# A change to a kernel

A Trainium2 kernel in Tile. Each change is traced through the code before it is run; then its result is given, and at the end why.

## The inputs

From the reference program:

~~~python
D_MODEL = 1024
BATCH = 1
SEQ = 1024
DEPTH = 1
GRID_W = 64
CTX_LEN = 256
A_HEADS = 4
A_DK = 128
A_DV = 128
A_KW = A_HEADS * A_DK
A_VW = A_HEADS * A_DV
A_CHUNK = 16
B_WIDTH = 1024
B_HEADDIM = 64
B_HEADS = B_WIDTH // B_HEADDIM
B_GROUPS = 4
B_HPG = B_HEADS // B_GROUPS
B_STATE = 128
B_CONV = 5
B_CONV_CH = B_WIDTH + 2 * B_GROUPS * B_STATE
B_CHUNK = 128
IN_SIZES = (A_KW, A_KW, A_KW, A_VW, A_VW, B_WIDTH, B_CONV_CH, B_HEADS, B_HEADS, D_MODEL, D_MODEL)
IN_COLS = sum(IN_SIZES)
IN_SPLITS = tuple(int(s) for s in np.cumsum(IN_SIZES)[:-1])
DN_ALPHA = (2 * DEPTH) ** 0.25
DN_BETA = (8 * DEPTH) ** -0.25
LN_EPS = 1e-5
RMS_EPS = 1e-6
F_FLOOR = 1e-30
kernel_name = "hybrid_hgrn2_ssd_prefix_dit"
_first_inputs = setup_inputs
_narrow_inputs = setup_inputs
~~~

The reference program's inputs, by name, type and shape:

~~~text
x: float32 [1, 1024, 1024]
c: float32 [1, 1024]
ctx: float32 [1, 256, 1024]
c_ctx: float32 [1024]
w_mod: float32 [1, 1024, 3072]
b_mod: float32 [1, 3072]
w_in: float32 [1, 1024, 7712]
a_lb_logits: float32 [2, 1, 512]
a_norm_w: float32 [1, 128]
b_conv_w: float32 [1, 5, 2048]
b_conv_b: float32 [1, 2048]
b_dt_bias: float32 [1, 2, 16]
b_a_log: float32 [1, 2, 16]
b_d: float32 [1, 16]
b_norm_w: float32 [1, 1024]
w_proj_a: float32 [1, 512, 1024]
w_proj_b: float32 [1, 1024, 1024]
w_out: float32 [1, 1024, 1024]
ln_g: float32 [1, 1024]
ln_b: float32 [1, 1024]
~~~

## The kernel

This version passes the check below. Parts that the changes do not touch are left out, as marked.

~~~python
import numpy as np
import concourse.bass as bass
from concourse import mybir
P = 128
D = 1024
KT = D // P
L = 1024
LC = 256
NT = L // P
NTC = LC // P
NTA = NT + NTC
ROW = 64
DN_ALPHA = 2.0 ** 0.25
LN_EPS = 1e-5
RMS_EPS = 1e-6
F_FLOOR = 1e-30
AH = 4
BH = 16
BG = 4
HPG = 4
O_Q, O_FF, O_FB, O_I, O_G, O_Z, O_X, O_DT, O_GA, O_GB = (
    0, 512, 1024, 1536, 2048, 2560, 3584, 5632, 5664, 6688)
LEVELS = (1, 2, 4, 8, 16, 32, 64)
AHEAD = 600
AHEAD = 600
AHEAD = 600
F32 = mybir.dt.float32
F32R = mybir.dt.float32r
U8 = mybir.dt.uint8
AF = mybir.ActivationFunctionType
ALU = mybir.AluOpType
PSUM = bass.MemoryType.PSUM
DRAM = bass.MemoryType.DRAM
C_ID, C_LE, C_GE, C_ONE, C_SEL, C_TOT = 0, 128, 256, 384, 512, 576
def constants():
    r = np.arange(P)
    cols = [np.eye(P), r[:, None] <= r[None, :], r[:, None] >= r[None, :], np.ones((P, P)),
            np.tile(np.eye(NT).reshape(1, -1), (P, 1))]
    x = r[:, None] ^ r[None, :]
    masks = [(x >= h) & (x < 2 * h) for h in LEVELS]
    return (np.concatenate([np.asarray(a, np.float32) for a in cols], axis=1),
            np.concatenate(masks, axis=1).astype(np.float32))
def sub(t, base, dims):
    return bass.AP(t.tensor, t.offset + base, [list(t.ap[0])] + [list(d) for d in dims])
def hybrid(tc, x, c, ctx, c_ctx, w_mod, b_mod, w_in, lb_logits, a_norm_w, conv_w, conv_b, dt_bias,
           a_log, b_d, b_norm_w, w_pa, w_pb, w_o, ln_g, ln_b, consts, masks, out):
    from contextlib import ExitStack
    nc = tc.nc
    V, S, T, G = nc.vector, nc.scalar, nc.tensor, nc.gpsimd
    x2, ctx2 = x[0], ctx[0]
    w_in3 = w_in[0].rearrange("(k p) c -> p k c", p=P)
# ... lines 52 to 55 left out
    def pool(st, name, bufs=1, **kw):
        return st.enter_context(tc.tile_pool(name=name, bufs=bufs, **kw))
    with root:
        cp = pool(root, "const")
        wp = pool(root, "wstream", 2)
# ... lines 61 to 63 left out
        def pj(name):
            return ps.tile([P, 512], F32, tag="pj", bufs=3, name=name)
        def sc(name):
            return ps.tile([P, 512], F32, tag="sc", bufs=5, name=name)
        def h4(name, dtype=F32, shape=(P, L)):
            return hp.tile(list(shape), dtype, tag="h4", bufs=20, name=name)
        def ahead(n=AHEAD):
            return tc.high_priority(offset=n)
        cst = cp.tile([P, C_TOT], F32, name="cst")
        nc.sync.dma_start(cst, consts)
        ident = cst[:, C_ID:C_ID + P]
        m_le = cst[:, C_LE:C_LE + P]
        m_ge = cst[:, C_GE:C_GE + P]
        ones = cst[:, C_ONE:C_ONE + P]
        sel = lambda i: cst[:, C_SEL + i * NT:C_SEL + (i + 1) * NT]
        epsr = cp.tile([P, 1], F32, name="epsr")
        V.memset(epsr, RMS_EPS)
        epsl = cp.tile([P, 1], F32, name="epsl")
        V.memset(epsl, LN_EPS)
        ya_d = dp.tile([AH * P, L], F32, name="ya_d")
        yb_d = dp.tile([D, L], F32, name="yb_d")
        ga_d = dp.tile([D, L], F32, name="ga_d")
        gb_d = dp.tile([D, L], F32, name="gb_d")
        cum_d = dp.tile([2, BH, L], F32, name="cum_d")
        ecum_d = dp.tile([2, BH, L], F32, name="ecum_d")
        def split(raw, hi, lo):
            S.copy(hi, raw)
            V.tensor_tensor(lo, raw, hi, ALU.subtract)
        def load_w(src, kn, n, name):
            with ahead():
                raw = wp.tile([P, kn, n], F32, tag="wr", name=name + "r")
                hi = wp.tile([P, kn, n], F32R, tag="wh", name=name + "h")
                lo = wp.tile([P, kn, n], F32R, tag="wl", name=name + "l")
                nc.sync.dma_start(raw, src)
                split(raw, hi, lo)
            return hi, lo
        def mm3(dst, pairs, first=True, last=True):
            n = len(pairs)
            for i, ((ah, al), (bh, bl)) in enumerate(pairs):
                T.matmul(dst, ah, bh, start=(first and i == 0), stop=False)
                T.matmul(dst, al, bh, start=False, stop=False)
                T.matmul(dst, ah, bl, start=False, stop=(last and i == n - 1))
# ... lines 106 to 108 left out
        parts_l = [(0, 512), (512, 512)]
        parts_a = parts_l + [(L, LC)]
        def hsl(k, t0, n):
            if t0 < L:
                return hh[k][:, t0:t0 + n], hl[k][:, t0:t0 + n]
            return hc[k // 4][:, k % 4, :], hc[2 + k // 4][:, k % 4, :]
        def w_col(col, name):
            return load_w(w_in3[:, :, col:col + P], KT, P, name)
        def proj(col, parts, name, w=None):
            hi, lo = w or w_col(col, name)
            for t0, n in parts:
                acc = pj(f"{name}_{t0}")
                mm3(acc[:, :n], [((hi[:, k, :], lo[:, k, :]), hsl(k, t0, n)) for k in range(KT)])
                yield t0, n, acc[:, :n]
        with ExitStack() as st:
            sp = pool(st, "stage")
            nrow = 73
            rows = sp.tile([P, P], F32, name="rows")
# ... lines 127 to 134 left out
            rows2 = sp.tile([P, P], F32, name="rows2")
            S.dma_start(rows2[:80, :], conv_w[0].rearrange("t (b p) -> (t b) p", p=P))
            bd8 = sp.tile([8, 2], F32, name="bd8")
            S.dma_start(bd8, b_d[0].rearrange("(j i) -> j i", i=2))
            bdr = sp.tile([8, 2, 64], F32, name="bdr")
            V.tensor_copy(bdr, bd8[:].unsqueeze(2).broadcast_to([8, 2, 64]))
            wms, xs = {}, {}
            def load_mod(k):
                wms[k] = sp.tile([P, KT, 2, P], F32, tag="wm", bufs=3, name=f"wm{k}")
                for s_ in range(2):
                    nc.sync.dma_start(wms[k][:, :, s_, :], w_mod3[:, :, s_, k * P:(k + 1) * P])
            def load_x(src, i, n):
                for j in range(n):
                    xt = sp.tile([P, D], F32, name=f"xt{i + j}")
                    r = (i + j) % NT
                    nc.sync.dma_start(xt, src[r * P:(r + 1) * P, :])
                    xs[i + j] = xt
            load_mod(0)
            load_x(x2, 0, 4)
            w_ff = w_col(O_FF, "f00")
            load_mod(1)
            w_fb = w_col(O_FB, "f10")
            load_x(x2, 4, 4)
            load_mod(2)
            load_x(ctx2, 8, 2)
            par = cp.tile([P, 176], F32, name="par")
            tp = sc("tp")
            T.transpose(tp[:, :nrow], rows[:nrow, :], ident[:nrow, :nrow])
# ... lines 163 to 172 left out
            cact = cp.tile([P, 16], F32, name="cact")
# ... lines 174 to 177 left out
            modc = cp.tile([P, 2, KT, 2], F32, name="modc")
            for k in range(KT):
# ... lines 180 to 185 left out
                mrow = sp.tile([2, 256], F32, tag="mrow", bufs=2, name=f"mrow{k}")
# ... lines 187 to 192 left out
                for t0, n in parts_a:
# ... lines 194 to 197 left out
                    hm = sp.tile([P, 512], F32, tag="hm", bufs=3, name=f"hm{t0}_{k}")
# ... lines 199 to 206 left out
            sm = sp.tile([P, 8], F32, name="sm")
            mx = sp.tile([P, 8], F32, name="mx")
            lbc = cp.tile([P, 8], F32, name="lbc")
            oml = cp.tile([P, 8], F32, name="oml")
# ... lines 211 to 221 left out
        NQ = 2 * NTA * BH
        DT = tp_.tile([P, 2, NTA, BH], F32, name="DT")
        NCU = tp_.tile([P, 2, NTA, BH], F32, name="NCU")
        WU = tp_.tile([P, 2, NTA, BH], F32, name="WU")
        DEC = tp_.tile([P, 2, NTA, BH], F32, name="DEC")
        gst = ExitStack()
        gp = pool(gst, "gla")
        mk8 = gp.tile([P, len(LEVELS) * P], U8, name="mk8")
        mk = gp.tile([P, L], F32, tag="KX", bufs=2, name="mk")[:, :len(LEVELS) * P]
        nc.sync.dma_start(mk, masks)
        V.tensor_copy(mk8, mk)
        NA = NTA * P
        def gt(tag, bufs, shape, name):
            return gp.tile([P] + list(shape), F32, tag=tag, bufs=bufs, name=name)
        def a_proj(h, pre=None):
            u = {}
            Tt = gt("T", 2, [2, NA], f"T{h}")
            for d, o in ((0, O_FF), (1, O_FB)):
                if pre is None:
                    gen = proj(o + h * P, parts_a, f"f{d}{h}")
                else:
                    gen = [(t0, n, pre[1][d, t0][:, :n]) for t0, n in parts_l]
                    gen += list(proj(0, parts_a[2:], f"f{d}{h}", w=pre[0][d]))
                for t0, n, acc in gen:
                    with ahead():
                        S.activation(Tt[:, d, t0:t0 + n], acc, AF.Sigmoid)
                V.tensor_scalar(Tt[:, d, :], Tt[:, d, :], oml[:, d * 4 + h:d * 4 + h + 1],
                                lbc[:, d * 4 + h:d * 4 + h + 1], ALU.mult, ALU.add)
            u["T"] = Tt
            vt = gt("vt", 2, [NTA, P], f"vt{h}")
            for t0, n, acc in proj(O_I + h * P, parts_a, f"i{h}"):
                with ahead():
                    iT = gt("kt", 3, [512], f"iT{h}_{t0}")
                    S.copy(iT[:, :n], acc)
                tv = sc(f"tv{h}_{t0}")
                for i in range(n // P):
                    T.transpose(tv[:, i * P:(i + 1) * P], iT[:, i * P:(i + 1) * P], ident)
                S.copy(vt[:, t0 // P:(t0 + n) // P, :], tv[:, :n].rearrange("p (a b) -> p a b", b=P))
            u["v"] = vt
            q = gt("q", 2, [L], f"q{h}")
            for t0, n, acc in proj(O_Q + h * P, parts_l, f"q{h}"):
                with ahead():
                    S.copy(q[:, t0:t0 + n], acc)
            u["q"] = q
            return u
        def a_gate(h):
            gs = gt("ky", 2, [L], f"gs{h}")
            for t0, n, acc in proj(O_G + h * P, parts_l, f"g{h}"):
                with ahead():
                    S.activation(gs[:, t0:t0 + n], acc, AF.Silu)
            return gs
        def a_scan(h, u):
            Tt, vt, q = u["T"], u["v"], u["q"]
            K = gt("K", 1, [2, NA], f"K{h}")
            S.activation(K, Tt, AF.Identity, scale=-1.0, bias=1.0)
            V.tensor_scalar(Tt, Tt, F_FLOOR, None, ALU.max)
            Q = gt("Q", 1, [2, L], f"Q{h}")
            for d in range(2):
                V.tensor_tensor(Q[:, d, :], q, Tt[:, 1 - d, :L], ALU.mult)
            kk = gt("ky", 2, [L], f"kk{h}")
            V.tensor_tensor(kk, K[:, 0, :L], K[:, 1, :L], ALU.add)
            PT = gt("PT", 1, [L], f"PT{h}")
            for b in range(2):
                pd = sc(f"pd{h}_{b}")
                for i in range(4):
                    t = (b * 4 + i) * P
                    T.matmul(pd[:, i * P:(i + 1) * P], kk[:, t:t + P], q[:, t:t + P], start=True, stop=True)
                S.copy(PT[:, b * 512:(b + 1) * 512], pd)
            Ka, Qa, Ta = K[:], Q[:], Tt[:]
            for li, lv in enumerate(LEVELS):
                w = 2 * lv
                KX = gt("KX", 2, [L], f"KX{h}_{lv}")
# ... lines 294 to 307 left out
                V.tensor_tensor(qv, qv, sub(Ta, NA + lv, [[w, L // w], [-NA - lv, 2], [0, lv]]), ALU.mult)
                ta = sub(Ta, 0, [[NA, 2], [w, NA // w]])
                V.tensor_tensor(ta, ta, sub(Ta, lv, [[NA, 2], [w, NA // w]]), ALU.mult)
            Sa = gt("S", 1, [2, NT, P], f"S{h}")
            S0 = gt("S0", 1, [2, P], f"S0{h}")
            for d, order in ((0, (8, 9, 0, 1, 2, 3, 4, 5, 6)), (1, (9, 8, 7, 6, 5, 4, 3, 2, 1))):
                prev = None
                for b0 in range(0, 9, 4):
# ... lines 316 to 318 left out
                        T.transpose(tk[:, j * P:(j + 1) * P], K[:, d, i * P:(i + 1) * P], ident)
                    kt = gt("kt", 3, [512], f"kt{h}_{d}_{b0}")
                    S.copy(kt[:, :len(tiles) * P], tk[:, :len(tiles) * P])
                    ub = sc(f"ub{h}_{d}_{b0}")
                    for j, i in enumerate(tiles):
                        T.matmul(ub[:, j * P:(j + 1) * P], kt[:, j * P:(j + 1) * P], vt[:, i, :], start=True, stop=True)
                    for j, i in enumerate(tiles):
# ... lines 326 to 332 left out
                            nxt = Sa[:, d, dst, :]
                            V.scalar_tensor_tensor(nxt, prev, Tt[:, d, i * P:i * P + 1], uj, ALU.mult, ALU.add)
                        prev = nxt
            return PT, Sa, Q
        def rms_rows(ss, n, alloc, name):
            rs = cp.tile([NT, P], F32, tag="rs", bufs=1, name=f"rs_{name}")
            S.activation(rs, ss[:NT, :P], AF.Sqrt, scale=1.0 / n, bias=epsr[:NT, :])
            V.reciprocal(rs, rs)
            rd = dp.tile([NT, P], F32, name=f"rd_{name}")
            nc.sync.dma_start(rd, rs)
            rb = alloc(f"rb_{name}")
            nc.sync.dma_start(rb, bass.AP(rd.tensor, rd[:].offset, [[0, P], [1, L]]))
            return rb
        def a_out(h, u, PT, Sa, Q, gs):
            vt = u["v"]
            ss = sc(f"ss{h}")
            for b in range(2):
                po = sc(f"po{h}_{b}")
                for i in range(4):
                    t = b * 4 + i
                    o = po[:, i * P:(i + 1) * P]
                    T.matmul(o, vt[:, t, :], PT[:, t * P:(t + 1) * P], start=True, stop=False)
                    T.matmul(o, Sa[:, 0, t, :], Q[:, 1, t * P:(t + 1) * P], start=False, stop=False)
                    T.matmul(o, Sa[:, 1, t, :], Q[:, 0, t * P:(t + 1) * P], start=False, stop=True)
                osq = gt("kt", 3, [512], f"osq{h}_{b}")
                S.activation(osq, po, AF.Square)
                V.tensor_tensor(gs[:, b * 512:(b + 1) * 512], po, gs[:, b * 512:(b + 1) * 512], ALU.mult)
                for i in range(4):
                    t = b * 4 + i
                    T.matmul(ss[:NT, :P], sel(t), osq[:, i * P:(i + 1) * P], start=(t == 0), stop=(t == NT - 1))
            rb = rms_rows(ss, P, lambda n: gt("ky", 2, [L], n), f"a{h}")
            V.scalar_tensor_tensor(gs, gs, na_col, rb, ALU.mult, ALU.mult)
            nc.sync.dma_start(ya_d[h * P:(h + 1) * P, :], gs)
        def gate_proj(o, dst, b, alloc, name):
            for t0, n, acc in proj(o + b * P, parts_l, f"{name}{b}"):
                with ahead():
                    g = alloc(f"{name}{b}_{t0}")
                    S.activation(g, acc, AF.Sigmoid)
                    nc.sync.dma_start(dst[b * P:(b + 1) * P, t0:t0 + n], g)
        def time_steps():
            wd_r = wp.tile([P, KT, 32], F32, tag="wr", name="wd_r")
            nc.sync.dma_start(wd_r, w_in3[:, :, O_DT:O_DT + 32])
            wd = wp.tile([P, KT, 2, 32], F32R, tag="wh", name="wd")
            S.copy(wd[:, :, 0, :], wd_r)
            V.tensor_tensor(wd[:, :, 1, :], wd_r, wd[:, :, 0, :], ALU.subtract)
            dtp = gt("K", 1, [2, NA], "dtp")[:64, 0, :]
            for t0, n in parts_a:
                acc = pj(f"dt{t0}")
# ... lines 381 to 383 left out
                    T.matmul(acc[:64, :n], a, hi, start=(k == 0), stop=False)
                    T.matmul(acc[:64, :n], a, lo, start=False, stop=(k == KT - 1))
                S.copy(dtp[:, t0:t0 + n], acc[:64, :n])
            w1, w2 = gt("ky", 2, [L], "dtw1"), gt("ky", 2, [L], "dtw2")
            w3, w4 = gt("KX", 2, [L], "dtw3"), gt("KX", 2, [L], "dtw4")
            q4 = lambda a: a.rearrange("p (a b c) -> p a b c", a=2, b=NTA)
            dtf, e, sr = (w1[:, i * NQ:(i + 1) * NQ] for i in range(3))
# ... lines 391 to 398 left out
            for i in range(NTA):
                dst = ta[:, i * 64:(i + 1) * 64] if i < NT else tb[:, (i - NT) * 64:(i - NT + 1) * 64]
                T.transpose(dst, dtp[:, i * P:(i + 1) * P], ident[:64, :64])
            dtx = q4(dtf)
            for bank, i0, n in ((ta, 0, NT), (tb, NT, NTC)):
                half = lambda o: sub(bank[:], o, [[16, 2], [64, n], [1, BH]])
                S.copy(dtx[:, :, i0:i0 + n, :], half(0))
# ... lines 406 to 418 left out
            fl = lambda t: t[:].rearrange("p a b c -> p (a b c)")
            V.scalar_tensor_tensor(fl(DT), dtf, 0.0, ac, ALU.max, ALU.add)
            V.tensor_tensor(q4(daf), DT, bcast(an), ALU.mult)
            cu, to = sc("cu"), sc("to")
            N1 = NTA * BH
            T.matmul(cu[:, :N1], m_le, daf[:, :N1], start=True, stop=True)
            T.matmul(cu[:, N1:2 * N1], m_ge, daf[:, N1:], start=True, stop=True)
# ... lines 426 to 429 left out
            V.tensor_tensor(fl(WU), to[:, :NQ], CUf, ALU.subtract)
            S.activation(fl(WU), fl(WU), AF.Exp)
            V.tensor_tensor(fl(WU), fl(WU), fl(DT), ALU.mult)
            crow, erow = gt("Q", 1, [2, L], "crow")[:BH], gt("S", 1, [2, L], "erow")[:BH]
            for d in range(2):
                for b in range(2):
                    tr = sc(f"cr{d}{b}")
# ... lines 437 to 439 left out
                    S.activation(erow[:, d, b * 512:(b + 1) * 512], tr[:BH, :], AF.Exp)
            nc.sync.dma_start(cum_d[:].rearrange("d h t -> h d t"), crow)
            nc.sync.dma_start(ecum_d[:].rearrange("d h t -> h d t"), erow)
        u = a_proj(0, ((w_ff, w_fb), accs))
        time_steps()
        for h in range(AH):
            r = a_scan(h, u)
            gs = a_gate(h)
            a_out(h, u, *r, gs)
            if h + 1 < AH:
                u = a_proj(h + 1)
        for b in range(KT):
            gate_proj(O_GA, ga_d, b, lambda n: gt("kt", 3, [512], n), "ga")
        gst.close()
        sst = ExitStack()
        bp = pool(sst, "ssd")
        def bt_(tag, bufs, shape, name):
            return bp.tile([P] + list(shape), F32, tag=tag, bufs=bufs, name=name)
        def conv(acc, n, dst, blk, row, name):
            with ahead():
                raw = bt_("raw", 3, [512], f"rw{name}")
                S.copy(raw[:, :n], acc)
                S.activation(dst, acc, AF.Identity, scale=cw_col(2, blk), bias=cb_col(blk))
            d3 = dst.rearrange("p (a b) -> p a b", b=row)
            r3 = raw[:, :n].rearrange("p (a b) -> p a b", b=row)
            for t, o in ((0, -2), (1, -1), (3, 1), (4, 2)):
                a, z = max(0, -o), row - max(0, o)
                V.scalar_tensor_tensor(d3[:, :, a:z], r3[:, :, a + o:z + o], cw_col(t, blk), d3[:, :, a:z],
                                       ALU.mult, ALU.add)
            S.activation(dst, dst, AF.Silu)
        def b_proj(g):
            xc = bt_("xc", 2, [2, L], f"xc{g}")
            xcc = bt_("xcc", 1, [2, LC], f"xcc{g}")
            for j in range(2):
                blk = 2 * g + j
                for t0, n, acc in proj(O_X + blk * P, parts_a, f"x{blk}"):
                    dst = xc[:, j, t0:t0 + n] if t0 < L else xcc[:, j, :]
                    conv(acc, n, dst, blk, ROW if t0 < L else LC, f"x{blk}_{t0}")
            Bc = bt_("bc", 3, [L], f"B{g}")
            Bcc = bt_("bcc", 1, [LC], f"Bc{g}")
            for t0, n, acc in proj(O_X + D + g * P, parts_a, f"B{g}"):
                dst = Bc[:, t0:t0 + n] if t0 < L else Bcc[:]
                conv(acc, n, dst, 8 + g, ROW if t0 < L else LC, f"B{g}_{t0}")
            Cc = bt_("bc", 3, [L], f"C{g}")
            for t0, n, acc in proj(O_X + D + 512 + g * P, parts_l, f"C{g}"):
                conv(acc, n, Cc[:, t0:t0 + n], 12 + g, ROW, f"C{g}_{t0}")
            return dict(xc=xc, xcc=xcc, B=Bc, Bc=Bcc, C=Cc)
        def b_scan(g, u):
            xc, Bc, Cc = u["xc"], u["B"], u["C"]
            xt = bt_("xt", 1, [NT, 2 * P], f"xt{g}")
# ... lines 490 to 494 left out
                        src = xc[:, j, (i0 + i) * P:(i0 + i + 1) * P] if i0 < NT else u["xcc"][:, j, i * P:(i + 1) * P]
                        T.transpose(tx[:, i * 256 + j * P:i * 256 + (j + 1) * P], src, ident)
                S.copy(xt[:, i0:i0 + 2, :] if i0 < NT else xtc, tx[:].rearrange("p (a b) -> p a b", a=2))
            bt = bt_("ez", 4, [NT, P], f"bt{g}")
            btc = bt_("AM", 4, [NTC, P], f"btc{g}")
            for i0, n in ((8, 2), (0, 4), (4, 4)):
                tx = sc(f"bb{g}_{i0}")
                for i in range(n):
                    src = Bc[:, (i0 + i) * P:(i0 + i + 1) * P] if i0 < NT else u["Bc"][:, i * P:(i + 1) * P]
                    T.transpose(tx[:, i * P:(i + 1) * P], src, ident)
                S.copy(bt[:, i0:i0 + n, :] if i0 < NT else btc, tx[:, :n * P].rearrange("p (a b) -> p a b", a=n))
            x_tok = lambda i: xt[:, i, :] if i < NT else xtc[:, i - NT, :]
            b_tok = lambda i: bt[:, i, :] if i < NT else btc[:, i - NT, :]
            y = xc
            for j in range(2):
# ... lines 510 to 517 left out
                for dst, m in ((CBu, m_le), (CBl, m_ge)):
                    V.tensor_tensor(dst[:, b * 512:(b + 1) * 512].rearrange("p (a b) -> p a b", b=P), c3,
                                    m.unsqueeze(1).broadcast_to([P, 4, P]), ALU.mult)
            orders = ((8, 9, 0, 1, 2, 3, 4, 5, 6, 7), (9, 8, 7, 6, 5, 4, 3, 2, 1, 0))
            prev = [None, None]
            ed = [None, None]
            for pos in range(NTA):
                for d in range(2):
                    i = orders[d][pos]
                    if i < NT:
                        b = i // 4
                        if pos == 2 or pos == 6:
                            ed[d] = bt_("ez", 4, [2, 512], f"e{g}_{d}_{b}")
                            for j in range(2):
                                h0 = HPG * g + 2 * j
                                src = ecum_d[d, h0, b * 512:b * 512 + 512]
# ... lines 534 to 550 left out
                                    ALU.mult)
                    ub = sc(f"bu{g}_{d}_{i}")
                    T.matmul(ub[:, :256], b_tok(i), xw[:].rearrange("p a b -> p (a b)"), start=True, stop=True)
                    ns = bt_("st", 4, [256], f"st{g}_{d}_{i}")
                    if pos == 0:
                        S.copy(ns, ub[:, :256])
                    else:
                        for hq in range(HPG):
                            V.scalar_tensor_tensor(ns[:, hq * 64:(hq + 1) * 64], prev[d][:, hq * 64:(hq + 1) * 64],
                                                   DEC[:, d, i, HPG * g + hq:HPG * g + hq + 1],
                                                   ub[:, hq * 64:(hq + 1) * 64], ALU.mult, ALU.add)
                    prev[d] = ns
            for j in range(2):
                for b in range(2):
                    yi = sc(f"yi{g}_{j}_{b}")
                    for hd_ in range(2):
# ... lines 567 to 571 left out
                        A, M = bt_("AM", 4, [512], f"A{hd}_{b}"), bt_("AM", 4, [512], f"M{hd}_{b}")
# ... lines 573 to 580 left out
                                                   ALU.mult, ALU.add)
                        S.activation(A, A, AF.Exp)
                        V.tensor_tensor(M, M, A, ALU.mult)
                        for i in range(4):
                            t = b * 4 + i
                            T.matmul(yi[hd_ * 64:(hd_ + 1) * 64, i * P:(i + 1) * P], xt[:, t, hq * 64:(hq + 1) * 64],
                                     M[:, i * P:(i + 1) * P], start=True, stop=True)
                    ysl = y[:, j, b * 512:(b + 1) * 512]
                    V.tensor_tensor(ysl, ysl, yi, ALU.add)
            return y
        yb = {}
        def b_out(g, y):
            ss = sc(f"bss{g}")
            for j in range(2):
                blk = 2 * g + j
                zs = bt_("ez", 4, [L], f"z{blk}")
                for t0, n, acc in proj(O_Z + blk * P, parts_l, f"z{blk}"):
                    with ahead():
                        S.activation(zs[:, t0:t0 + n], acc, AF.Silu)
                V.tensor_tensor(y[:, j, :], y[:, j, :], zs, ALU.mult)
                for b in range(2):
                    sq = bt_("AM", 4, [512], f"sq{blk}_{b}")
                    S.activation(sq, y[:, j, b * 512:(b + 1) * 512], AF.Square)
                    for i in range(4):
                        t = b * 4 + i
                        T.matmul(ss[:NT, :P], sel(t), sq[:, i * P:(i + 1) * P], start=(j == 0 and t == 0),
                                 stop=(j == 1 and t == NT - 1))
            rb = rms_rows(ss, 2 * P, lambda n: bt_("ez", 4, [L], n), f"b{g}")
            for j in range(2):
                blk = 2 * g + j
                V.scalar_tensor_tensor(y[:, j, :], y[:, j, :], nb_col(blk), rb, ALU.mult, ALU.mult)
                if g + 1 < BG:
                    nc.sync.dma_start(yb_d[blk * P:(blk + 1) * P, :], y[:, j, :])
                else:
                    yb[blk] = (h4(f"ybh{blk}", F32R), h4(f"ybl{blk}", F32R))
                    split(y[:, j, :], *yb[blk])
        gb_alloc = lambda n: bt_("raw", 3, [512], n)
        gates = list(range(KT))
        u = b_proj(0)
        for g in range(BG):
            y = b_scan(g, u)
            b_out(g, y)
            if g + 1 < BG:
                u = b_proj(g + 1)
                gate_proj(O_GB, gb_d, gates.pop(0), gb_alloc, "gb")
        for b in gates:
            gate_proj(O_GB, gb_d, b, gb_alloc, "gb")
        pa3 = w_pa[0].rearrange("(k p) c -> p k c", p=P)
        pb3 = w_pb[0].rearrange("(k p) c -> p k c", p=P)
        def load_y(src, k, hi, lo, raw, name):
            nc.sync.dma_start(raw, src[k * P:(k + 1) * P, :])
            split(raw, hi, lo)
            return hi, lo
# ... lines 634 to 647 left out
        with ExitStack() as st:
            fp = pool(st, "fin")
            def f4(name, dtype=F32, shape=(P, L)):
                return fp.tile(list(shape), dtype, tag="f4", bufs=24, name=name)
# ... lines 652 to 683 left out
            for nh in range(2):
                cs = slice(nh * 512, (nh + 1) * 512)
                wo = []
                for k in range(KT):
                    with ahead():
                        wr = wp.tile([P, 512], F32, tag="wr", name=f"wor{nh}_{k}")
# ... lines 690 to 693 left out
                for t in range(NT):
# ... lines 695 to 698 left out
                    if nh == 0:
                        rr.append(f4(f"r{t}"))
                        nc.sync.dma_start(rr[t], x2[ts, :])
                        st_.append(cp.tile([P, 2, 6], F32, name=f"bs{t}"))
                    r, bs = rr[t], st_[t]
                    go = wp.tile([P, 512], F32, tag="wh", name=f"go{nh}_{t}")
# ... lines 705 to 709 left out
                    mv = cp.tile([P, 4], F32, tag="mv", bufs=2, name=f"mv{t}")
# ... lines 711 to 716 left out
_INS = ['x', 'c', 'ctx', 'c_ctx', 'w_mod', 'b_mod', 'w_in', 'a_lb_logits', 'a_norm_w', 'b_conv_w', 'b_conv_b',
        'b_dt_bias', 'b_a_log', 'b_d', 'b_norm_w', 'w_proj_a', 'w_proj_b', 'w_out', 'ln_g', 'ln_b']
def kernel(**inputs):
# ... lines 720 to 724 left out
    for name, a in [(n, inputs[n]) for n in _INS] + list(zip(("consts", "masks"), constants())):
        a = np.ascontiguousarray(a)
        arrays[f"in_{name}_dram"] = a
        args.append(nc.dram_tensor(f"in_{name}_dram", a.shape, mybir.dt.from_np(a.dtype), kind="ExternalInput").ap())
    o = nc.dram_tensor("out_0_dram", (1, L, D), F32, kind="ExternalOutput").ap()
# ... lines 730 to 734 left out
~~~

## The check

Each version is built for the chip and then run in the instruction-level simulator with its race detector on. The run must end, and the outputs must be finite and agree with the reference within bounds. A version can fail by a data race, a semaphore race, a deadlock, NaN or inf, wrong values, a read of memory that it has not written, or a refusal by the build. The simulator fills memory that was never written with NaN and refuses most reads of bytes that still belong to an earlier tile. Tile gives a tile its slot at its first write; tiles of one tag take their slots in the order in which the code first writes them, while other ready work may be reordered; a deadlock over slots is found when the kernel is built.

## Change 1, to the kernel above

~~~diff
--- before.py
+++ after.py
@@ -1,3 +1,5 @@
+from collections import deque
+from itertools import chain
 import numpy as np
 import concourse.bass as bass
 from concourse import mybir
@@ -22,8 +24,9 @@
     0, 512, 1024, 1536, 2048, 2560, 3584, 5632, 5664, 6688)
 LEVELS = (1, 2, 4, 8, 16, 32, 64)
 AHEAD = 600
-AHEAD = 600
-AHEAD = 600
+GRAIN = 512
+FILL_T, FILL_A, FILL_B = 1.0, 1.0, 1.0
+GATES = (1, 1, 1, 5)
 F32 = mybir.dt.float32
 F32R = mybir.dt.float32r
 U8 = mybir.dt.uint8
@@ -42,6 +45,30 @@
             np.concatenate(masks, axis=1).astype(np.float32))
 def sub(t, base, dims):
     return bass.AP(t.tensor, t.offset + base, [list(t.ap[0])] + [list(d) for d in dims])
+class Fill:
+    def __init__(self):
+        self.q = deque()
+    def add(self, gen, name):
+        self.q.append((name, gen))
+    def step(self):
+        while self.q:
+            try:
+                return next(self.q[0][1])
+            except StopIteration:
+                self.q.popleft()
+        return None
+    def until(self, name):
+        while any(n == name for n, _ in self.q):
+            self.step()
+    def window(self, scan, rate):
+        due = 0.0
+        for w in scan:
+            due += w * rate
+            while due > 0:
+                done = self.step()
+                if done is None:
+                    break
+                due -= done
 def hybrid(tc, x, c, ctx, c_ctx, w_mod, b_mod, w_in, lb_logits, a_norm_w, conv_w, conv_b, dt_bias,
            a_log, b_d, b_norm_w, w_pa, w_pb, w_o, ln_g, ln_b, consts, masks, out):
     from contextlib import ExitStack
@@ -70,7 +97,8 @@
         def ahead(n=AHEAD):
             return tc.high_priority(offset=n)
         cst = cp.tile([P, C_TOT], F32, name="cst")
-        nc.sync.dma_start(cst, consts)
+        with tc.high_priority():
+            nc.sync.dma_start(cst, consts)
         ident = cst[:, C_ID:C_ID + P]
         m_le = cst[:, C_LE:C_LE + P]
         m_ge = cst[:, C_GE:C_GE + P]
@@ -149,14 +177,15 @@
                     r = (i + j) % NT
                     nc.sync.dma_start(xt, src[r * P:(r + 1) * P, :])
                     xs[i + j] = xt
-            load_mod(0)
-            load_x(x2, 0, 4)
-            w_ff = w_col(O_FF, "f00")
-            load_mod(1)
-            w_fb = w_col(O_FB, "f10")
-            load_x(x2, 4, 4)
-            load_mod(2)
-            load_x(ctx2, 8, 2)
+            with tc.high_priority():
+                load_mod(0)
+                load_x(x2, 0, 4)
+                w_ff = w_col(O_FF, "f00")
+                load_mod(1)
+                w_fb = w_col(O_FB, "f10")
+                load_x(x2, 4, 4)
+                load_mod(2)
+                load_x(ctx2, 8, 2)
             par = cp.tile([P, 176], F32, name="par")
             tp = sc("tp")
             T.transpose(tp[:, :nrow], rows[:nrow, :], ident[:nrow, :nrow])
@@ -233,18 +262,18 @@
         NA = NTA * P
         def gt(tag, bufs, shape, name):
             return gp.tile([P] + list(shape), F32, tag=tag, bufs=bufs, name=name)
-        def a_proj(h, pre=None):
-            u = {}
+        def a_proj(h, u, pre=None):
             Tt = gt("T", 2, [2, NA], f"T{h}")
             for d, o in ((0, O_FF), (1, O_FB)):
                 if pre is None:
                     gen = proj(o + h * P, parts_a, f"f{d}{h}")
                 else:
                     gen = [(t0, n, pre[1][d, t0][:, :n]) for t0, n in parts_l]
-                    gen += list(proj(0, parts_a[2:], f"f{d}{h}", w=pre[0][d]))
+                    gen = chain(gen, proj(0, parts_a[2:], f"f{d}{h}", w=pre[0][d]))
                 for t0, n, acc in gen:
                     with ahead():
                         S.activation(Tt[:, d, t0:t0 + n], acc, AF.Sigmoid)
+                    yield n / GRAIN
                 V.tensor_scalar(Tt[:, d, :], Tt[:, d, :], oml[:, d * 4 + h:d * 4 + h + 1],
                                 lbc[:, d * 4 + h:d * 4 + h + 1], ALU.mult, ALU.add)
             u["T"] = Tt
@@ -257,19 +286,21 @@
                 for i in range(n // P):
                     T.transpose(tv[:, i * P:(i + 1) * P], iT[:, i * P:(i + 1) * P], ident)
                 S.copy(vt[:, t0 // P:(t0 + n) // P, :], tv[:, :n].rearrange("p (a b) -> p a b", b=P))
+                yield n / GRAIN
             u["v"] = vt
             q = gt("q", 2, [L], f"q{h}")
             for t0, n, acc in proj(O_Q + h * P, parts_l, f"q{h}"):
                 with ahead():
                     S.copy(q[:, t0:t0 + n], acc)
+                yield n / GRAIN
             u["q"] = q
-            return u
-        def a_gate(h):
-            gs = gt("ky", 2, [L], f"gs{h}")
+        def a_gate(h, u):
             for t0, n, acc in proj(O_G + h * P, parts_l, f"g{h}"):
                 with ahead():
-                    S.activation(gs[:, t0:t0 + n], acc, AF.Silu)
-            return gs
+                    if t0 == 0:
+                        u["gs"] = gt("ky", 2, [L], f"gs{h}")
+                    S.activation(u["gs"][:, t0:t0 + n], acc, AF.Silu)
+                yield n / GRAIN
         def a_scan(h, u):
             Tt, vt, q = u["T"], u["v"], u["q"]
             K = gt("K", 1, [2, NA], f"K{h}")
@@ -280,6 +311,7 @@
                 V.tensor_tensor(Q[:, d, :], q, Tt[:, 1 - d, :L], ALU.mult)
             kk = gt("ky", 2, [L], f"kk{h}")
             V.tensor_tensor(kk, K[:, 0, :L], K[:, 1, :L], ALU.add)
+            yield 1.0
             PT = gt("PT", 1, [L], f"PT{h}")
             for b in range(2):
                 pd = sc(f"pd{h}_{b}")
@@ -287,6 +319,7 @@
                     t = (b * 4 + i) * P
                     T.matmul(pd[:, i * P:(i + 1) * P], kk[:, t:t + P], q[:, t:t + P], start=True, stop=True)
                 S.copy(PT[:, b * 512:(b + 1) * 512], pd)
+            yield 1.0
             Ka, Qa, Ta = K[:], Q[:], Tt[:]
             for li, lv in enumerate(LEVELS):
                 w = 2 * lv
@@ -308,6 +341,7 @@
                 V.tensor_tensor(qv, qv, sub(Ta, NA + lv, [[w, L // w], [-NA - lv, 2], [0, lv]]), ALU.mult)
                 ta = sub(Ta, 0, [[NA, 2], [w, NA // w]])
                 V.tensor_tensor(ta, ta, sub(Ta, lv, [[NA, 2], [w, NA // w]]), ALU.mult)
+                yield 1.0
             Sa = gt("S", 1, [2, NT, P], f"S{h}")
             S0 = gt("S0", 1, [2, P], f"S0{h}")
             for d, order in ((0, (8, 9, 0, 1, 2, 3, 4, 5, 6)), (1, (9, 8, 7, 6, 5, 4, 3, 2, 1))):
@@ -319,6 +353,7 @@
                         T.transpose(tk[:, j * P:(j + 1) * P], K[:, d, i * P:(i + 1) * P], ident)
                     kt = gt("kt", 3, [512], f"kt{h}_{d}_{b0}")
                     S.copy(kt[:, :len(tiles) * P], tk[:, :len(tiles) * P])
+                    yield 0.3
                     ub = sc(f"ub{h}_{d}_{b0}")
                     for j, i in enumerate(tiles):
                         T.matmul(ub[:, j * P:(j + 1) * P], kt[:, j * P:(j + 1) * P], vt[:, i, :], start=True, stop=True)
@@ -333,7 +368,8 @@
                             nxt = Sa[:, d, dst, :]
                             V.scalar_tensor_tensor(nxt, prev, Tt[:, d, i * P:i * P + 1], uj, ALU.mult, ALU.add)
                         prev = nxt
-            return PT, Sa, Q
+                    yield 0.2
+            yield from a_out(h, u, PT, Sa, Q)
         def rms_rows(ss, n, alloc, name):
             rs = cp.tile([NT, P], F32, tag="rs", bufs=1, name=f"rs_{name}")
             S.activation(rs, ss[:NT, :P], AF.Sqrt, scale=1.0 / n, bias=epsr[:NT, :])
@@ -343,8 +379,9 @@
             rb = alloc(f"rb_{name}")
             nc.sync.dma_start(rb, bass.AP(rd.tensor, rd[:].offset, [[0, P], [1, L]]))
             return rb
-        def a_out(h, u, PT, Sa, Q, gs):
+        def a_out(h, u, PT, Sa, Q):
             vt = u["v"]
+            gs = u["gs"]
             ss = sc(f"ss{h}")
             for b in range(2):
                 po = sc(f"po{h}_{b}")
@@ -357,6 +394,7 @@
                 osq = gt("kt", 3, [512], f"osq{h}_{b}")
                 S.activation(osq, po, AF.Square)
                 V.tensor_tensor(gs[:, b * 512:(b + 1) * 512], po, gs[:, b * 512:(b + 1) * 512], ALU.mult)
+                yield 0.5
                 for i in range(4):
                     t = b * 4 + i
                     T.matmul(ss[:NT, :P], sel(t), osq[:, i * P:(i + 1) * P], start=(t == 0), stop=(t == NT - 1))
@@ -369,12 +407,14 @@
                     g = alloc(f"{name}{b}_{t0}")
                     S.activation(g, acc, AF.Sigmoid)
                     nc.sync.dma_start(dst[b * P:(b + 1) * P, t0:t0 + n], g)
+                yield n / GRAIN
         def time_steps():
-            wd_r = wp.tile([P, KT, 32], F32, tag="wr", name="wd_r")
-            nc.sync.dma_start(wd_r, w_in3[:, :, O_DT:O_DT + 32])
-            wd = wp.tile([P, KT, 2, 32], F32R, tag="wh", name="wd")
-            S.copy(wd[:, :, 0, :], wd_r)
-            V.tensor_tensor(wd[:, :, 1, :], wd_r, wd[:, :, 0, :], ALU.subtract)
+            with ahead():
+                wd_r = wp.tile([P, KT, 32], F32, tag="wr", name="wd_r")
+                nc.sync.dma_start(wd_r, w_in3[:, :, O_DT:O_DT + 32])
+                wd = wp.tile([P, KT, 2, 32], F32R, tag="wh", name="wd")
+                S.copy(wd[:, :, 0, :], wd_r)
+                V.tensor_tensor(wd[:, :, 1, :], wd_r, wd[:, :, 0, :], ALU.subtract)
             dtp = gt("K", 1, [2, NA], "dtp")[:64, 0, :]
             for t0, n in parts_a:
                 acc = pj(f"dt{t0}")
@@ -384,6 +424,7 @@
                     T.matmul(acc[:64, :n], a, hi, start=(k == 0), stop=False)
                     T.matmul(acc[:64, :n], a, lo, start=False, stop=(k == KT - 1))
                 S.copy(dtp[:, t0:t0 + n], acc[:64, :n])
+                yield 0.0
             w1, w2 = gt("ky", 2, [L], "dtw1"), gt("ky", 2, [L], "dtw2")
             w3, w4 = gt("KX", 2, [L], "dtw3"), gt("KX", 2, [L], "dtw4")
             q4 = lambda a: a.rearrange("p (a b c) -> p a b c", a=2, b=NTA)
@@ -399,6 +440,7 @@
             for i in range(NTA):
                 dst = ta[:, i * 64:(i + 1) * 64] if i < NT else tb[:, (i - NT) * 64:(i - NT + 1) * 64]
                 T.transpose(dst, dtp[:, i * P:(i + 1) * P], ident[:64, :64])
+            yield 1.0
             dtx = q4(dtf)
             for bank, i0, n in ((ta, 0, NT), (tb, NT, NTC)):
                 half = lambda o: sub(bank[:], o, [[16, 2], [64, n], [1, BH]])
@@ -419,6 +461,7 @@
             fl = lambda t: t[:].rearrange("p a b c -> p (a b c)")
             V.scalar_tensor_tensor(fl(DT), dtf, 0.0, ac, ALU.max, ALU.add)
             V.tensor_tensor(q4(daf), DT, bcast(an), ALU.mult)
+            yield 3.0
             cu, to = sc("cu"), sc("to")
             N1 = NTA * BH
             T.matmul(cu[:, :N1], m_le, daf[:, :N1], start=True, stop=True)
@@ -430,6 +473,7 @@
             V.tensor_tensor(fl(WU), to[:, :NQ], CUf, ALU.subtract)
             S.activation(fl(WU), fl(WU), AF.Exp)
             V.tensor_tensor(fl(WU), fl(WU), fl(DT), ALU.mult)
+            yield 1.0
             crow, erow = gt("Q", 1, [2, L], "crow")[:BH], gt("S", 1, [2, L], "erow")[:BH]
             for d in range(2):
                 for b in range(2):
@@ -440,16 +484,23 @@
                     S.activation(erow[:, d, b * 512:(b + 1) * 512], tr[:BH, :], AF.Exp)
             nc.sync.dma_start(cum_d[:].rearrange("d h t -> h d t"), crow)
             nc.sync.dma_start(ecum_d[:].rearrange("d h t -> h d t"), erow)
-        u = a_proj(0, ((w_ff, w_fb), accs))
-        time_steps()
+        fill = Fill()
+        ua = [{} for _ in range(AH)]
+        fill.add(a_proj(0, ua[0], ((w_ff, w_fb), accs)), "a0")
+        for _ in range(2 * len(parts_a)):
+            fill.step()
+        fill.window(time_steps(), FILL_T)
+        fill.until("a0")
         for h in range(AH):
-            r = a_scan(h, u)
-            gs = a_gate(h)
-            a_out(h, u, *r, gs)
+            fill.add(a_gate(h, ua[h]), f"g{h}")
             if h + 1 < AH:
-                u = a_proj(h + 1)
-        for b in range(KT):
-            gate_proj(O_GA, ga_d, b, lambda n: gt("kt", 3, [512], n), "ga")
+                fill.add(a_proj(h + 1, ua[h + 1]), f"a{h + 1}")
+            else:
+                for b in range(KT):
+                    fill.add(gate_proj(O_GA, ga_d, b, lambda n: gt("kt", 3, [512], n), "ga"), "ga")
+            fill.window(a_scan(h, ua[h]), FILL_A)
+            fill.until(f"a{h + 1}")
+        fill.until("ga")
         gst.close()
         sst = ExitStack()
         bp = pool(sst, "ssd")
@@ -467,7 +518,7 @@
                 V.scalar_tensor_tensor(d3[:, :, a:z], r3[:, :, a + o:z + o], cw_col(t, blk), d3[:, :, a:z],
                                        ALU.mult, ALU.add)
             S.activation(dst, dst, AF.Silu)
-        def b_proj(g):
+        def b_proj(g, u):
             xc = bt_("xc", 2, [2, L], f"xc{g}")
             xcc = bt_("xcc", 1, [2, LC], f"xcc{g}")
             for j in range(2):
@@ -475,15 +526,18 @@
                 for t0, n, acc in proj(O_X + blk * P, parts_a, f"x{blk}"):
                     dst = xc[:, j, t0:t0 + n] if t0 < L else xcc[:, j, :]
                     conv(acc, n, dst, blk, ROW if t0 < L else LC, f"x{blk}_{t0}")
+                    yield n / GRAIN
             Bc = bt_("bc", 3, [L], f"B{g}")
             Bcc = bt_("bcc", 1, [LC], f"Bc{g}")
             for t0, n, acc in proj(O_X + D + g * P, parts_a, f"B{g}"):
                 dst = Bc[:, t0:t0 + n] if t0 < L else Bcc[:]
                 conv(acc, n, dst, 8 + g, ROW if t0 < L else LC, f"B{g}_{t0}")
+                yield n / GRAIN
             Cc = bt_("bc", 3, [L], f"C{g}")
             for t0, n, acc in proj(O_X + D + 512 + g * P, parts_l, f"C{g}"):
                 conv(acc, n, Cc[:, t0:t0 + n], 12 + g, ROW, f"C{g}_{t0}")
-            return dict(xc=xc, xcc=xcc, B=Bc, Bc=Bcc, C=Cc)
+                yield n / GRAIN
+            u.update(xc=xc, xcc=xcc, B=Bc, Bc=Bcc, C=Cc)
         def b_scan(g, u):
             xc, Bc, Cc = u["xc"], u["B"], u["C"]
             xt = bt_("xt", 1, [NT, 2 * P], f"xt{g}")
@@ -503,6 +557,7 @@
                     src = Bc[:, (i0 + i) * P:(i0 + i + 1) * P] if i0 < NT else u["Bc"][:, i * P:(i + 1) * P]
                     T.transpose(tx[:, i * P:(i + 1) * P], src, ident)
                 S.copy(bt[:, i0:i0 + n, :] if i0 < NT else btc, tx[:, :n * P].rearrange("p (a b) -> p a b", a=n))
+            yield 0.5
             x_tok = lambda i: xt[:, i, :] if i < NT else xtc[:, i - NT, :]
             b_tok = lambda i: bt[:, i, :] if i < NT else btc[:, i - NT, :]
             y = xc
@@ -518,6 +573,7 @@
                 for dst, m in ((CBu, m_le), (CBl, m_ge)):
                     V.tensor_tensor(dst[:, b * 512:(b + 1) * 512].rearrange("p (a b) -> p a b", b=P), c3,
                                     m.unsqueeze(1).broadcast_to([P, 4, P]), ALU.mult)
+            yield 0.5
             orders = ((8, 9, 0, 1, 2, 3, 4, 5, 6, 7), (9, 8, 7, 6, 5, 4, 3, 2, 1, 0))
             prev = [None, None]
             ed = [None, None]
@@ -560,6 +616,7 @@
                                                    DEC[:, d, i, HPG * g + hq:HPG * g + hq + 1],
                                                    ub[:, hq * 64:(hq + 1) * 64], ALU.mult, ALU.add)
                     prev[d] = ns
+                    yield 0.3
             for j in range(2):
                 for b in range(2):
                     yi = sc(f"yi{g}_{j}_{b}")
@@ -581,26 +638,36 @@
                                                    ALU.mult, ALU.add)
                         S.activation(A, A, AF.Exp)
                         V.tensor_tensor(M, M, A, ALU.mult)
+                        yield 0.6
                         for i in range(4):
                             t = b * 4 + i
                             T.matmul(yi[hd_ * 64:(hd_ + 1) * 64, i * P:(i + 1) * P], xt[:, t, hq * 64:(hq + 1) * 64],
                                      M[:, i * P:(i + 1) * P], start=True, stop=True)
                     ysl = y[:, j, b * 512:(b + 1) * 512]
                     V.tensor_tensor(ysl, ysl, yi, ALU.add)
-            return y
+            yield from b_out(g, y, u)
         yb = {}
-        def b_out(g, y):
+        def z_proj(g, u):
+            for j in range(2):
+                blk = 2 * g + j
+                zs = None
+                for t0, n, acc in proj(O_Z + blk * P, parts_l, f"z{blk}"):
+                    with ahead():
+                        if zs is None:
+                            zs = u[f"z{j}"] = bt_("ez", 4, [L], f"z{blk}")
+                        S.activation(zs[:, t0:t0 + n], acc, AF.Silu)
+                    yield n / GRAIN
+        def b_out(g, y, u):
+            fill.until(f"z{g}")
             ss = sc(f"bss{g}")
             for j in range(2):
                 blk = 2 * g + j
-                zs = bt_("ez", 4, [L], f"z{blk}")
-                for t0, n, acc in proj(O_Z + blk * P, parts_l, f"z{blk}"):
-                    with ahead():
-                        S.activation(zs[:, t0:t0 + n], acc, AF.Silu)
+                zs = u[f"z{j}"]
                 V.tensor_tensor(y[:, j, :], y[:, j, :], zs, ALU.mult)
                 for b in range(2):
                     sq = bt_("AM", 4, [512], f"sq{blk}_{b}")
                     S.activation(sq, y[:, j, b * 512:(b + 1) * 512], AF.Square)
+                    yield 0.2
                     for i in range(4):
                         t = b * 4 + i
                         T.matmul(ss[:NT, :P], sel(t), sq[:, i * P:(i + 1) * P], start=(j == 0 and t == 0),
@@ -615,16 +682,20 @@
                     yb[blk] = (h4(f"ybh{blk}", F32R), h4(f"ybl{blk}", F32R))
                     split(y[:, j, :], *yb[blk])
         gb_alloc = lambda n: bt_("raw", 3, [512], n)
-        gates = list(range(KT))
-        u = b_proj(0)
+        ub_ = [{} for _ in range(BG)]
+        fill.add(b_proj(0, ub_[0]), "b0")
+        fill.until("b0")
+        gate = 0
         for g in range(BG):
-            y = b_scan(g, u)
-            b_out(g, y)
+            fill.add(z_proj(g, ub_[g]), f"z{g}")
             if g + 1 < BG:
-                u = b_proj(g + 1)
-                gate_proj(O_GB, gb_d, gates.pop(0), gb_alloc, "gb")
-        for b in gates:
-            gate_proj(O_GB, gb_d, b, gb_alloc, "gb")
+                fill.add(b_proj(g + 1, ub_[g + 1]), f"b{g + 1}")
+            for _ in range(GATES[g]):
+                fill.add(gate_proj(O_GB, gb_d, gate, gb_alloc, "gb"), "gb")
+                gate += 1
+            fill.window(b_scan(g, ub_[g]), FILL_B)
+            fill.until(f"b{g + 1}")
+        fill.until("gb")
         pa3 = w_pa[0].rearrange("(k p) c -> p k c", p=P)
         pb3 = w_pb[0].rearrange("(k p) c -> p k c", p=P)
         def load_y(src, k, hi, lo, raw, name):
~~~

### Trace

**1. The diff, in order.**
- Imports, `GRAIN`, `FILL_*`, `GATES=(1,1,1,5)`, class `Fill`: Python only.
- `cst` load and the first loads of `wm`, `xt`, `wr`: now under `tc.high_priority()`.
- `a_proj`: generator, lazy `chain`; tags `T`, `vt`, `kt`, `q`, PSUM `pj`, `sc`.
- `a_gate`: `gs` (tag `ky`) created at its first part.
- `a_scan`, `a_out`: yields; `a_out` takes `u["gs"]`.
- `gate_proj`, `time_steps`: yields; the `wd` load is ahead.
- Driver A: queue of projections stepped inside `time_steps` and `a_scan`.
- `b_proj`, `b_scan`: yields. `z_proj` split out of `b_out`; its `zs` uses tag `ez`, 4 slots.
- Driver B: `z{g}`, `b{g+1}` and gates stepped inside `b_scan`.

**2. The Fill class.** Does code after the last yield of a generator run? `until("a0")` steps while the name is queued, and only `StopIteration` pops it, so `u["q"] = q` and `u.update(...)` have run. Step may enter the next generator in the same call, which is harmless. `fill.until(f"z{g}")` is called from the scan, never from a queued generator, so no generator is re-entered.

**3. Opening and time_steps.** Six steps consume f0 and f1, three parts each. The chain runs the context projection after the two prepared parts of each direction; `w_ff` and `w_fb` are used before `wd` takes a `wh` slot. The three `yield 0.0` give due = 0, so no projection enters the `wd` loop. At `yield 1.0` one step of `i0` adds `tv` beside `ta` and `tb`: three `sc` slots of five, if those two are `sc` tiles (their line is left out). `dtp` (K), `dtw*` (ky, KX), `crow` (Q) and `erow` (S) share no tag with a_proj. The high-priority loads write three `wm` tiles into three slots and two `wr` into two.

**4. Window A, tag `ky` (2).** The write order is `kk0`, then after `yield 1.0` `gs0`, then `rb0`. `kk0` ends with the `pd` matmuls, so `rb0` has its slot. `kk1` and `gs1` follow the last uses of `gs0` and `rb0`. Is `gs` complete before `a_out`? The gate costs 2.0 and the scan yields 1 + 1 + 7 + 6·0.5 = 12 first, with `g{h}` at the queue's head. Complete.

**5. Window A, other tags.** `T`, `vt`, `q` have two slots: head h and head h+1, the latter filled in scan h. Head h+2 is queued only after scan h is wholly emitted. `kt` (3): one scan tile is held over `yield 0.3`, and each `iT` is read in its own step. In `a_out`, `ss` and `po` make two `sc`. `pj` tiles are each written and drained in one step.

**6. Window B, tags `xcc`, `bcc`, `bc`.** `xcc` and `bcc` have one slot. Both are transposed before the first `yield 0.5`, and `b{g+1}` comes after four `z` steps. `bc` (3): `B{g}`, `C{g}`, `B{g+1}`; `C{g+1}` wants the slot of `B{g}`, whose printed reads before the position loop are done (lines 510 to 517 are left out). `xc` (2) holds groups g and g+1. In `b_out(3)` the four `h4` tiles match the four `hc` slots, free once b3 is complete.

**7. Window B, tag `ez` (4), group 0.** Who holds it? `bt`, four `ed` tiles, two `zs`, one `rb`. The queue at the start is z0, b1, gb, since `until("b0")` emptied it. By hand:
- `bt` is written: slot 1. `yield 0.5`: due 0.5, one step: z blk 0, first half, `zs` takes slot 2; due −0.5.
- `yield 0.5` after CB: due 0, no step.
- pos 0, d 0: 0.3, one step (second half), due −0.7. d 1: −0.4.
- pos 1, d 0: −0.1. d 1: 0.2, one step: z blk 1, first half, `zs` takes slot 3; due −0.8.
- pos 2, d 0: i = 0, `ed[0]` takes slot 4.
- pos 2, d 1: i = 7, `ed[1] = bt_("ez", 4, ...)` is a fifth tile.

Before the change `zs` was created in `b_out`, after the scan, so bt and two `ed` made three.

**8. Can one of the four be released before `ed[1]` is written?**
- The two `zs`: their reader is `V.tensor_tensor(y[:, j, :], y[:, j, :], zs, ALU.mult)`, over the whole of `y`. The scan's contribution for d 1, i = 7 goes into that `y`, and the only purpose of `ed[1]` is the contributions of d 1 for i = 7 to 4. So these two wait on `ed[1]`.
- `bt`: read by `b_tok(i)` up to pos 9 (i = 7 for d 0, i = 0 for d 1). Its `ub` tiles are `sc` tiles, first written in code order among all later `sc` tiles. The d 1 outputs from pos 2 on cannot be finished without `ed[1]`.
- `ed[0]`: half b = 0, used by d 0 for i = 0..3, pos 2 to 5; the next `ed[0]` comes at pos 6.

**9. Could d 0 run ahead to pos 5 and release `ed[0]`?** Lines 534 to 550, which use `ed`, are left out. The scale is a [P, 2, 512] row image, so the product of state output and `ed` must pass through some tile before it is added to `y`. If that tile has a rotating tag that both directions share, the one of pos 2, d 1 must be first written before that of pos 3, d 0. It waits on `ed[1]`, so pos 3 waits too, and `ed[0]` stays held. An in-place product in PSUM would leave a gap. Then at pos 6 the second `ed[1]` again makes five, beside `bt`, two `zs` and the new `ed[0]`; d 0 would have to run to pos 9 while outputs of d 1 pile up in the five `sc` slots with `ub` tiles between them. That path is narrow.

**10. Do later groups differ?** They may start with leftover gate steps before z, but group 0 meets the fifth tile already. Raising priority by `ahead()` does not help: `zs` is first written before `ed` in code order and keeps its slot.

**11. Weighing.** The A half closes. In the B half, tag `ez` has four slots and five live tiles at pos 2, d 1: `bt`, two `zs` that only the end of the scan frees, `ed[0]`, and `ed[1]`. The wait for a slot closes on itself, and the build's scheduling would find it. The remaining doubt lies in the left-out use of `ed`. The forecast is a slot deadlock.

Verdict before the run: it deadlocks (chance of passing: 6 in 100).

### Result

The version deadlocked.

~~~text
DeadlockException: Deadlock detected!
Tile e0_1_1_4426 (needed by I-4427, InstDMACopy from kernel.py::590) is waiting for a slot of tag 'ez' of pool 'ssd' (bufs=4); all of that tag's slots are held by bt0_4250, e0_0_0_4408, z0_4299, z1_4406.
Tile M1_1_4931 (needed by I-4934, InstActivation from kernel.py::636) is waiting for a slot of tag 'AM' of pool 'ssd' (bufs=4); all of that tag's slots are held by A1_1_4930, M0_0_4779, M0_1_4905, M1_0_4844.
Tile fg2_1_5084 (needed by I-5085, InstDMACopy from kernel.py::628) is waiting for a slot of tag 'fg' of pool 'ssd' (bufs=2); all of that tag's slots are held by fg2_0_4989, fg3_0_5056.
Tile x5h_5983 (needed by I-5986, InstTensorCopy from kernel.py::118) is waiting for a slot of tag 'wh' of pool 'wstream' (bufs=2); all of that tag's slots are held by x4h_5757, z3h_5585.
Tile C2r_6400 (needed by I-6403, InstDMACopy from kernel.py::125) is waiting for a slot of tag 'wr' of pool 'wstream' (bufs=2); all of that tag's slots are held by B2r_6225, x5r_5982.
Tile z3_512_5677 (needed by I-5678, InstMatmult from kernel.py::131) is waiting for a slot of tag 'pj' of pool 'psum' (bufs=3); all of that tag's slots are held by z2_0_5456, z2_512_5507, z3_0_5590.
If the tiles on a line above must be live at the same time, raise bufs= for their tag or give some of them another tag.
  line 801, in kernel: with tile.TileContext(nc) as tc:
~~~

## Trying a fix

Step 7 found it: `e0_1_1` is the fifth live tile of `ez`, against `bt0`, `e0_0_0`, `z0` and `z1` in four slots. A repair must keep `zs` unwritten until the position loop is emitted; queueing `z_proj` behind `b_proj` and the gates does so without more space.

~~~diff
--- before.py
+++ after.py
@@ -688,5 +688,4 @@
         gate = 0
         for g in range(BG):
-            fill.add(z_proj(g, ub_[g]), f"z{g}")
             if g + 1 < BG:
                 fill.add(b_proj(g + 1, ub_[g + 1]), f"b{g + 1}")
@@ -694,4 +693,5 @@
                 fill.add(gate_proj(O_GB, gb_d, gate, gb_alloc, "gb"), "gb")
                 gate += 1
+            fill.add(z_proj(g, ub_[g]), f"z{g}")
             fill.window(b_scan(g, ub_[g]), FILL_B)
             fill.until(f"b{g + 1}")
~~~

The position loop ends at 7.0 due. Ahead of z stand 9.5 + 2 units in groups 0 to 2 and 10 in group 3, so `ez` regains its old order: `bt`, four `ed`, two `zs`, `rb`. `b_proj` now starts at the first yield; `xcc` and `B{g}` have finished their printed reads before their slots are wanted. No space is added. The left-out lines and a fault hidden behind the deadlock remain the risk. Chance of passing: 83 in 100.

The patched version passed the check.

The run confirms, in the simulator and not on a chip, that the deadlock is gone and that the patched version has no other fault that the check finds. The position loop ends at 6.4 due, not at 7.0. The tile numbers of the failing run show it: `M0_0_4779`, `M1_0_4844`, `M0_1_4905` and `M1_1_4931` lie 65, 61 and 26 apart, so a projection step follows the first and the second `yield 0.6` and none follows the third. Counted from 7.0, the steps would follow the first and the third; counted from 6.4, they fall as the numbers show. Two of the loop's twenty yields are thus skipped, in lines that are left out; only pos 9 can be skipped, since every other state has a later reader. The order of `ez` in the patch stays as stated.

The patch cures the deadlock but gives up overlap. The scan yields 6.4 + 8·0.6 = 11.2 before `b_out`, so none of the four z steps falls inside the scan in groups 0 to 2, and two do in group 3; `fill.until(f"z{g}")` emits the rest. "A repair must keep `zs` unwritten" is too strong: separate slots for `zs` would also break this cycle if memory has room for them.

## Why change 1 failed

By the check's rule a tile takes its slot at its first write, in code order within its tag; it keeps it until its last access, read or write. A cycle over slots is found at build. Before the change `zs` was first written in `b_out`, after every `ed` tile of its group, so no tile of that scan waited behind it.

On a chip. The build stops while the instructions are being ordered, so no program exists and nothing reaches a chip.

The trace in hindsight. The forecast of a slot deadlock was right, and step 7 decided it: its running `due` count recounts correctly. Step 8 gives the reason why the z tiles cannot be released.

Steps 8 and 9 rest partly on the left-out lines of the position loop: how late `bt` is read, and whether direction 0 could run on and release `ed[0]`. On the first, step 8 is one position off: pos 9 makes no state update, so the printed read of `bt` ends at pos 8. "That path is narrow" was a guess. The failing run settles that neither slot comes free; it does not show through which tile. The patched version leaves that question aside, since its z tiles are written only after the position loop.

To carry over. When work is moved so that it interleaves with a loop, list in code order the first writes of every tag the two now share, with each tile's last access, and check that at no first write all slots are held by tiles whose last accesses wait, directly or through another tag, on the tile about to be written.
